# Layer-1 weight hi/lo split moved from engine passes to casting and accumulating GpSimd DMAs, with deeper weight buffering

A Trainium2 kernel in Tile, reviewed for correctness before it was run.

## The reference

~~~python
import jax, jax.numpy as jnp
from jax import lax
import numpy as np
D_MODEL = 1024
BATCH = 1
SEQ = 512
DEPTH = 2
EXPAND = 2
D_INNER = EXPAND * D_MODEL
D_POOL = D_INNER // 2
D_SB = D_INNER - D_POOL
POOL_WINDOWS = (2, 4, 8, 16)
N_POOL_GROUPS = len(POOL_WINDOWS)
POOL_GROUP = D_POOL // N_POOL_GROUPS
SB_HEAD_DIM = 64
SB_HEADS = D_SB // SB_HEAD_DIM
SB_BLOCK = 128
CONV_WIDTH = 3
D_CONV = D_INNER
D_IN_EVEN = D_POOL + 3 * D_SB + D_INNER
D_IN_ODD = 3 * D_CONV + D_INNER
N_EVEN = (DEPTH + 1) // 2
N_ODD = DEPTH // 2
EPS = 1e-6
kernel_name = "hybrid_pool_stickbreak_shortconv_adaln"
def rmsnorm(x, g):
    xf = x.astype(jnp.float32)
    y = xf * lax.rsqrt(jnp.mean(xf * xf, axis=-1, keepdims=True) + EPS)
    return (y * g.astype(jnp.float32)).astype(x.dtype)
def adaln_params(c, w, b):
    m = jax.nn.silu(c) @ w + b
    shift, scale, gate = jnp.split(m, 3, axis=-1)
    return shift[:, None, :], scale[:, None, :], gate[:, None, :]
def pool_mixer(u, w_grp, scale):
    bsz, s, _ = u.shape
    uf = u.astype(jnp.float32)
    cs = jnp.cumsum(uf, axis=1)
    pos = jnp.arange(s, dtype=jnp.float32)
    outs = []
    for gi, w in enumerate(POOL_WINDOWS):
        sl = slice(gi * POOL_GROUP, (gi + 1) * POOL_GROUP)
        cg = cs[..., sl]
        prev = jnp.pad(cg, ((0, 0), (w, 0), (0, 0)))[:, :s]
        count = jnp.minimum(pos + 1.0, float(w))[None, :, None]
        outs.append((cg - prev) / count - uf[..., sl])
    p = jnp.stack(outs, axis=2).astype(u.dtype)
    y = jnp.einsum('bsgc,gcd->bsgd', p, w_grp).reshape(bsz, s, D_POOL)
    return y * scale
def stick_breaking_attention(q, k, v):
    bsz, s, _, _ = q.shape
    qh, kh, vh = (jnp.swapaxes(t, 1, 2) for t in (q, k, v))
    inv_sqrt = 1.0 / np.sqrt(SB_HEAD_DIM).astype(np.float32)
    outs = []
    for blk in range(s // SB_BLOCK):
        q0 = blk * SB_BLOCK
        end = q0 + SB_BLOCK
        qb = qh[:, :, q0:end]
        kb = kh[:, :, :end]
        vb = vh[:, :, :end]
        z = jnp.einsum('bhqd,bhkd->bhqk', qb, kb).astype(jnp.float32) * inv_sqrt
        q_pos = jnp.arange(q0, end)[:, None]
        k_pos = jnp.arange(end)[None, :]
        causal = k_pos < q_pos
        log_fail = jnp.where(causal, -jax.nn.softplus(z), 0.0)
        after = lax.cumsum(log_fail, axis=3, reverse=True) - log_fail
        a = jnp.where(causal, jnp.exp(jax.nn.log_sigmoid(z) + after), 0.0)
        outs.append(jnp.einsum('bhqk,bhkd->bhqd', a.astype(vb.dtype), vb))
    o = jnp.concatenate(outs, axis=2)
    return jnp.swapaxes(o, 1, 2).reshape(bsz, s, SB_HEADS * SB_HEAD_DIM)
def even_mixer(h, w_in, pool_w, pool_scale, w_out):
    bsz, s, _ = h.shape
    proj = h @ w_in
    u_pool, q, k, v, gate = jnp.split(
        proj, [D_POOL, D_POOL + D_SB, D_POOL + 2 * D_SB, D_POOL + 3 * D_SB], axis=-1)
    y_pool = pool_mixer(u_pool, pool_w, pool_scale)
    shp = (bsz, s, SB_HEADS, SB_HEAD_DIM)
    y_sb = stick_breaking_attention(q.reshape(shp), k.reshape(shp), v.reshape(shp))
    y = jnp.concatenate([y_pool, y_sb], axis=-1) * jax.nn.silu(gate)
    return y @ w_out
def odd_mixer(h, w_in, conv_w, conv_b, w_out):
    s = h.shape[1]
    proj = h @ w_in
    gb, gc, u, gate = jnp.split(proj, [D_CONV, 2 * D_CONV, 3 * D_CONV], axis=-1)
    u = gc * u
    up = jnp.pad(u, ((0, 0), (CONV_WIDTH - 1, 0), (0, 0)))
    conv = conv_b + sum(up[:, j:j + s] * conv_w[j] for j in range(CONV_WIDTH))
    y = gb * conv * jax.nn.silu(gate)
    return y @ w_out
def setup_inputs(seed: int = 0) -> dict:
    key = jax.random.key(seed)
    ks = jax.random.split(key, 16)
    f32 = jnp.float32
    D = D_MODEL
    nrm = lambda k, shp, sc: jax.random.normal(k, shp, f32) * sc
    return {
        "x": nrm(ks[0], (BATCH, SEQ, D), 1.0),
        "c": nrm(ks[1], (BATCH, D), 1.0),
        "norm_g": 1.0 + nrm(ks[2], (DEPTH, D), 0.02),
        "ada_w": nrm(ks[3], (DEPTH, D, 3 * D), 0.1 * D ** -0.5),
        "ada_b": nrm(ks[4], (DEPTH, 3 * D), 0.01),
        "even_w_in": nrm(ks[5], (N_EVEN, D, D_IN_EVEN), D ** -0.5),
        "pool_w": nrm(ks[6], (N_EVEN, N_POOL_GROUPS, POOL_GROUP, POOL_GROUP), POOL_GROUP ** -0.5),
        "pool_scale": 1.0 + nrm(ks[7], (N_EVEN, D_POOL), 0.02),
        "even_w_out": nrm(ks[8], (N_EVEN, D_INNER, D), D_INNER ** -0.5),
        "odd_w_in": nrm(ks[9], (N_ODD, D, D_IN_ODD), D ** -0.5),
        "conv_w": nrm(ks[10], (N_ODD, CONV_WIDTH, D_CONV), CONV_WIDTH ** -0.5),
        "conv_b": nrm(ks[11], (N_ODD, D_CONV), 0.01),
        "odd_w_out": nrm(ks[12], (N_ODD, D_INNER, D), D_INNER ** -0.5),
        "final_g": 1.0 + nrm(ks[13], (D,), 0.02),
    }
def reference(x, c, norm_g, ada_w, ada_b, even_w_in, pool_w, pool_scale, even_w_out,
              odd_w_in, conv_w, conv_b, odd_w_out, final_g):
    for i in range(DEPTH):
        shift, scale, gate = adaln_params(c, ada_w[i], ada_b[i])
        h = rmsnorm(x, norm_g[i]) * (1.0 + scale) + shift
        j = i // 2
        if i % 2 == 0:
            y = even_mixer(h, even_w_in[j], pool_w[j], pool_scale[j], even_w_out[j])
        else:
            y = odd_mixer(h, odd_w_in[j], conv_w[j], conv_b[j], odd_w_out[j])
        x = x + ((1.0 + gate) * y).astype(x.dtype)
    return rmsnorm(x, final_g)
_drawn_inputs = setup_inputs
def setup_inputs(seed=0):
    import zlib
    import numpy as np
    out = dict(_drawn_inputs(seed))
    spreads = {}
    factors = {'ada_b': 2.971, 'pool_scale': 19.607, 'conv_b': 25.831, 'final_g': 7.533}
    for name, (base, spread) in spreads.items():
        noise = np.random.default_rng([zlib.crc32(name.encode()), seed]).standard_normal(out[name].shape)
        drawn = base * np.exp(spread * noise) if base else spread * noise
        out[name] = __import__('jax').numpy.asarray(drawn.astype(out[name].dtype))
    for name, factor in factors.items():
        out[name] = (out[name] * factor).astype(out[name].dtype)
    return out
~~~

## The kernel before

This version passed the check below.

~~~python
from contextlib import ExitStack
import concourse.bass as bass
import concourse.tile as tile
from concourse import mybir
from concourse.masks import make_identity
F32 = mybir.dt.float32
F32R = mybir.dt.float32r
AF = mybir.ActivationFunctionType
ALU = mybir.AluOpType
PSUM = bass.MemoryType.PSUM
PE = mybir.EngineType.PE
ACT = mybir.EngineType.Activation
DVE = mybir.EngineType.DVE
POOL = mybir.EngineType.Pool
SP = mybir.EngineType.SP
P = 128
S = 512
D = 1024
KT = D // P
EPS = 1e-6
WINDOWS = (2, 4, 8, 16)
PAD = 16
C_G = 0
C_B = 16
C_PS = 64
C_CW = 72
C_CB = 120
C_FG = 136
C_INV = 144
N_CST = 160
class Trunk:
    def __init__(self, ctx, tc, io):
        self.tc, self.nc, self.io = tc, tc.nc, io
        pool = lambda name, bufs, **kw: ctx.enter_context(tc.tile_pool(name=name, bufs=bufs, **kw))
        self.c1 = pool("c1", 1)
        self.wp = pool("wp", 2)
        self.yp = pool("yp", 9)
        self.ap = pool("ap", 1)
        self.tp = pool("tp", 2)
        self.pm = pool("pm", 3, space=PSUM)
        self.pz = pool("pz", 5, space=PSUM)
        self.units = []
        self.loaded = 0
        self.split_done = 0
        self.used = 0
    def t512(self, tag, n=S, bufs=2):
        return self.tp.tile([P, n], F32, tag=tag, name=tag, bufs=bufs)
    def hilo(self, hi, lo, src, eng=None, ordered=False):
        a = self.nc.scalar.copy(out=hi, in_=src)
        b = (eng or self.nc.vector).tensor_tensor(out=lo, in0=src, in1=hi.bitcast(F32), op=ALU.subtract)
        if ordered:
            self.tc.keep_in_program_order(a)
            self.tc.keep_in_program_order(b)
    def add_unit(self, src, cols=1024, lo_eng=None):
        self.units.append(dict(src=src, cols=cols, lo_eng=lo_eng, dst=None))
        return len(self.units) - 1
    def load_upto(self, n):
        while self.loaded < min(n, len(self.units)):
            u = self.units[self.loaded]
            u["raw"] = self.wp.tile([P, 1024], F32, tag="raw", name="raw", bufs=3)
            self.nc.sync.dma_start(u["raw"][:, : u["cols"]], u["src"])
            self.loaded += 1
    def split_upto(self, n, ordered=False):
        while self.split_done < min(n, len(self.units)):
            self.load_upto(self.split_done + 1)
            u = self.units[self.split_done]
            c = u["cols"]
            if u["dst"] is None:
                hi = self.wp.tile([P, 1024], F32R, tag="whi", name="whi", bufs=3)
                lo = self.wp.tile([P, 1024], F32R, tag="wlo", name="wlo", bufs=3)
            else:
                hi, lo = u["dst"]
            self.hilo(hi[:, :c], lo[:, :c], u["raw"][:, :c], u["lo_eng"], ordered)
            u["w"] = (hi, lo)
            self.split_done += 1
    def next_unit(self, ahead=2):
        i = self.used
        self.split_upto(i + 1)
        self.load_upto(i + 3)
        self.split_upto(i + 1 + ahead)
        self.load_upto(i + 4)
        self.used += 1
        return self.units[i]["w"]
    def ada_load(self, layer, part, kt, early=None):
        if early is not None:
            raw = early[:, (2 * kt + part) % 4]
        else:
            raw = self.wp.tile([P, 1024], F32, tag="araw", name="araw", bufs=3)
        self.nc.sync.dma_start(raw, self.io["ada"][layer, part * KT + kt])
        return raw
    def ada_dot(self, layer, part, kt, raw, ordered=False):
        nc = self.nc
        col = self.adacol(layer, part, kt)
        b = C_B + layer * 24 + part * KT + kt
        ins = nc.vector.tensor_tensor_reduce(
            raw, raw, self.cbc, 1.0, self.cst[:, b : b + 1], ALU.mult, ALU.add, col
        )
        if ordered:
            self.tc.keep_in_program_order(ins)
        if part == 1:
            nc.vector.scalar_tensor_tensor(
                col, col, 1.0, self.cst[:, C_G + layer * 8 + kt : C_G + layer * 8 + kt + 1], ALU.add, ALU.mult
            )
        elif part == 2:
            nc.vector.tensor_scalar_add(col, col, 1.0)
    def ada_next(self, n):
        for _ in range(min(n, len(self.ada_rest))):
            a = self.ada_rest.pop(0)
            self.ada_dot(*a, self.ada_load(*a), True)
    def adacol(self, layer, part, kt):
        i = layer * 24 + part * KT + kt
        return self.ada[:, i : i + 1]
    def square(self, kt, sl, out=None):
        sq = self.t512("t") if out is None else out
        n = sl.stop - sl.start
        self.nc.scalar.activation(sq[:, :n], self.x[kt][:, sl], AF.Square)
        return sq
    def colsum(self, ps, t, first, last):
        self.nc.tensor.matmul(ps, self.ones, t, start=first, stop=last)
    def rstd(self, ps, rs, sl):
        nc = self.nc
        n = sl.stop - sl.start
        y = rs[:, sl]
        nc.scalar.activation(y, ps, AF.Abs_reciprocal_sqrt, bias=self.eps, scale=1.0 / D)
        v = self.t512("sgp")[:, :n]
        r = self.t512("sgp")[:, :n]
        nc.scalar.activation(r, y, AF.Square)
        if n == S:
            nc.scalar.activation(v, ps, AF.Identity, bias=self.heps, scale=-0.5 / D)
        else:
            nc.vector.tensor_scalar(v, ps, -0.5 / D, -0.5 * EPS, ALU.mult, ALU.add)
        nc.vector.tensor_tensor(out=r, in0=r, in1=v, op=ALU.mult)
        nc.vector.scalar_tensor_tensor(y, r, 1.5, y, ALU.add, ALU.mult)
        return y
    def warm(self, n):
        ps = self.zbank()
        for _ in range(n):
            self.nc.tensor.matmul(ps, self.zero[:, :P], self.zero, start=True, stop=True)
    def preload_rsqrt(self, after):
        n = after.shape[0]
        self.nc.scalar.activation(self.junk[:n], after, AF.Abs_reciprocal_sqrt, bias=self.eps[:n], scale=0.0)
    def h_scale(self, layer, kt, rstd, sl):
        t = self.t512("t")[:, : sl.stop - sl.start]
        self.nc.vector.scalar_tensor_tensor(
            t, self.x[kt][:, sl], self.adacol(layer, 1, kt), rstd, ALU.mult, ALU.mult
        )
        return t
    def h_hi(self, layer, kt, t, sl):
        self.nc.scalar.activation(self.hh[kt][:, sl], t, AF.Identity, bias=self.adacol(layer, 0, kt))
    def h_lo(self, layer, kt, t, sl):
        self.nc.vector.scalar_tensor_tensor(
            self.hl[kt][:, sl], t, self.adacol(layer, 0, kt), self.hh[kt][:, sl].bitcast(F32), ALU.add, ALU.subtract
        )
    def make_h(self, layer, kt, rstd, sl):
        t = self.h_scale(layer, kt, rstd, sl)
        self.h_hi(layer, kt, t, sl)
        self.h_lo(layer, kt, t, sl)
    def mm3(self, ps, wh, wl, xh, xl, first, last):
        mm = self.nc.tensor.matmul
        mm(ps, wh, xh, start=first, stop=False)
        mm(ps, wh, xl, start=False, stop=False)
        mm(ps, wl, xh, start=False, stop=last)
    def mtile(self):
        wh, wl = self.next_unit()
        ps = self.pm.tile([P, S], F32, tag="m", name="m")
        for k in range(KT):
            c = slice(k * P, (k + 1) * P)
            self.mm3(ps, wh[:, c], wl[:, c], self.hh[k], self.hl[k], k == 0, k == KT - 1)
        return ps
    def ytile(self):
        return (
            self.yp.tile([P, S], F32R, tag="yh", name="yh"),
            self.yp.tile([P, S], F32R, tag="yl", name="yl"),
        )
    def silu_ps(self, ps, tag):
        sg = self.t512(tag)
        self.nc.scalar.activation(sg, ps, AF.Sigmoid)
        self.nc.vector.tensor_tensor(out=sg, in0=sg, in1=ps, op=ALU.mult)
        return sg
    def out_mm(self, ps, w, ys, ks, sl=slice(0, S), n=8):
        wh, wl = w
        for k in ks:
            c = slice(k * P, (k + 1) * P)
            yh, yl = ys[k]
            self.mm3(ps[:, sl], wh[:, c], wl[:, c], yh[:, sl], yl[:, sl], k == 0, k == n - 1)
    def x_add(self, layer, mt, ps, sl=slice(0, S)):
        x = self.x[mt][:, sl]
        self.nc.vector.scalar_tensor_tensor(x, ps[:, sl], self.adacol(layer, 2, mt), x, ALU.mult, ALU.add)
    def mbank(self):
        return self.pm.tile([P, S], F32, tag="m", name="m")
    def zbank(self):
        return self.pz.tile([P, S], F32, tag="z", name="zb")
    def outproj(self, layer, ys, hook=None):
        for mt in range(8):
            w = self.next_unit()
            ps = self.mbank()
            self.out_mm(ps, w, ys, range(8))
            self.x_add(layer, mt, ps)
            if hook:
                hook(mt)
    def outproj_norm(self, layer, ys, late=None):
        acc = []
        full, ha, hb = slice(0, S), slice(0, 256), slice(256, S)
        def post(mt, ps):
            self.x_add(layer, mt, ps)
            if mt == 0:
                acc.append(self.square(mt, full, self.t512("yt", bufs=1)))
            else:
                sq = self.square(mt, full)
                self.nc.vector.tensor_tensor(out=acc[0], in0=acc[0], in1=sq, op=ALU.add)
        first = 0
        if late:
            w0, w1 = self.next_unit(), self.next_unit(1)
            p0, p1 = self.mbank(), self.mbank()
            early = (0, 1, 4, 5, 6)
            self.out_mm(p0, w0, ys, early)
            late()
            self.out_mm(p1, w1, ys, early)
            for ks in ((2, 3), (7,)):
                self.out_mm(p0, w0, ys, ks)
                self.out_mm(p1, w1, ys, ks)
            post(0, p0)
            post(1, p1)
            first = 2
        for mt in range(first, 6):
            w = self.next_unit()
            ps = self.mbank()
            self.out_mm(ps, w, ys, range(8))
            post(mt, ps)
        w6, w7 = self.next_unit(), self.next_unit(4)
        p6, p7 = self.mbank(), self.mbank()
        rs = self.t512("u", S + PAD, 1)
        acc = acc[0]
        def post6(sl):
            self.x_add(layer, 6, p6, sl)
            sq = self.square(6, sl, self.t512("u0", S + PAD, 1))[:, :256]
            self.nc.vector.tensor_tensor(out=acc[:, sl], in0=acc[:, sl], in1=sq, op=ALU.add)
        def post7(sl):
            self.x_add(layer, 7, p7, sl)
            return self.square(7, sl, self.t512("u1", S + PAD, 1))[:, :256]
        def stats(sl, sq):
            ps = self.zbank()[:, :256]
            self.colsum(ps, acc[:, sl], True, False)
            self.colsum(ps, sq, False, True)
            return self.rstd(ps, rs, sl)
        self.out_mm(p6, w6, ys, range(8), ha)
        post6(ha)
        self.out_mm(p7, w7, ys, range(8), ha)
        sq = post7(ha)
        self.out_mm(p6, w6, ys, range(5), hb)
        ra = stats(ha, sq)
        self.out_mm(p6, w6, ys, range(5, 8), hb)
        post6(hb)
        self.out_mm(p7, w7, ys, range(8), hb)
        sq = post7(hb)
        return ra, lambda: stats(hb, sq)
    def qk_post(self, ps, which):
        nc = self.nc
        lo_half, hi_half = slice(0, 64), slice(64, 128)
        ap = self.ap
        if which == "q":
            qe = ap.tile([P, S], F32R, tag="qe", name="qe")
            qo = ap.tile([P, S], F32R, tag="qo", name="qo")
            nc.scalar.copy(out=qe[lo_half], in_=ps[lo_half])
            nc.scalar.copy(out=qo[hi_half], in_=ps[hi_half])
            nc.vector.tensor_tensor(out=qe[hi_half], in0=ps[lo_half], in1=qe[lo_half].bitcast(F32), op=ALU.subtract)
            nc.vector.tensor_tensor(out=qo[lo_half], in0=ps[hi_half], in1=qo[hi_half].bitcast(F32), op=ALU.subtract)
            self.q = (qe, qo)
        else:
            ks = []
            for own, oth, s in ((lo_half, hi_half, "e"), (hi_half, lo_half, "o")):
                kh = ap.tile([P, S], F32R, tag="kh" + s, name="kh" + s)
                kl = self.kl[s]
                nc.scalar.copy(out=kh[own], in_=ps[own])
                nc.scalar.copy(out=kh[oth], in_=ps[own])
                nc.vector.tensor_tensor(out=kl[own], in0=ps[own], in1=kh[own].bitcast(F32), op=ALU.subtract)
                ks.append((kh, kl))
            self.k = ks
    ZOFF = {3: 0, 2: 512, 0: 896, 1: 1024}
    TOFF = {0: 0, 1: 512, 3: 896, 2: 1024}
    def attn_z(self, par):
        nc = self.nc
        q = self.q[par]
        kh, kl = self.k[par]
        sw = self.ap.tile([P, 1280], F32, tag="s", name="s", bufs=2)
        fw = self.ap.tile([P, 1280], F32, tag="f", name="f", bufs=2)
        for blocks in ((3,), (2, 0), (1,)):
            ps = self.pz.tile([P, S], F32, tag="z", name="z")
            o0 = self.ZOFF[blocks[0]]
            for i in blocks:
                n = (i + 1) * P
                o = self.ZOFF[i] - o0
                qs = q[:, i * P : (i + 1) * P]
                nc.tensor.matmul(ps[:, o : o + n], qs, kh[:, :n], start=True, stop=False)
                nc.tensor.matmul(ps[:, o : o + n], qs, kl[:, :n], start=False, stop=True)
            w = sum((i + 1) * P for i in blocks)
            nc.scalar.activation(fw[:, o0 : o0 + w], ps[:, :w], AF.Sigmoid, scale=-0.125)
            nc.scalar.activation(sw[:, o0 : o0 + w], ps[:, :w], AF.Sigmoid, scale=0.125)
            for i in blocks:
                n = (i + 1) * P
                o = self.ZOFF[i]
                d = slice(o + i * P, o + n)
                nc.gpsimd.affine_select(
                    out=sw[:, d], in_=sw[:, d], pattern=[[-1, P]], compare_op=ALU.is_gt,
                    fill=0.0, base=0, channel_multiplier=1,
                )
                r = fw[:, o : o + n][:, ::-1]
                nc.vector.tensor_tensor_scan(r, r, self.mask[:, S - n :][:, ::-1], 1.0, ALU.mult, ALU.max)
        nc.vector.tensor_tensor(out=sw[:, :1279], in0=sw[:, :1279], in1=fw[:, 1:], op=ALU.mult)
        return sw
    def attn_t(self, sw):
        nc = self.nc
        ah = self.ap.tile([P, 1280], F32R, tag="ah", name="ah")
        al = self.ap.tile([P, 1280], F32R, tag="al", name="al")
        for cols in ((0,), (1, 3), (2,)):
            ps = self.pz.tile([P, S], F32, tag="z", name="z")
            o0 = self.TOFF[cols[0]]
            for kb in cols:
                for i in range(kb, 4):
                    so = self.ZOFF[i] + kb * P
                    do = self.TOFF[kb] + (i - kb) * P - o0
                    nc.tensor.transpose(ps[:, do : do + P], sw[:, so : so + P], self.ident)
            w = sum((4 - kb) * P for kb in cols)
            self.hilo(ah[:, o0 : o0 + w], al[:, o0 : o0 + w], ps[:, :w])
        return ah, al
    def attn_av(self, head, a):
        vs = self.vs
        ps = self.pm.tile([P, S], F32, tag="m", name="av")
        c = (head % 8) * P
        for n, t in enumerate(a):
            for kb in range(4):
                o = self.TOFF[kb]
                w = (4 - kb) * P
                self.nc.tensor.matmul(
                    ps[:, kb * P :], vs[:, kb, c : c + P], t[:, o : o + w],
                    start=(n == 0 and kb == 0), stop=(n == 1 and kb == 3),
                )
        return ps
    def av_post(self, par, ps, yt):
        nc = self.nc
        own = slice(0, 64) if par == 0 else slice(64, 128)
        oth = slice(64, 128) if par == 0 else slice(0, 64)
        nc.scalar.copy(out=yt[own], in_=ps[oth])
        nc.vector.tensor_tensor(out=yt[own], in0=ps[own], in1=yt[own], op=ALU.add)
    def v_post(self, ps, tb):
        nc = self.nc
        d = self.vs[:, tb].rearrange("p (g c) -> p g c", c=256)
        sp = ps.rearrange("p (g c) -> p g c", c=128)
        nc.scalar.copy(out=d[:, :, 0:64], in_=sp[:, :, 0:64])
        nc.scalar.copy(out=d[:, :, 192:256], in_=sp[:, :, 64:128])
        nc.vector.tensor_tensor(
            out=d[:, :, 64:128], in0=sp[:, :, 0:64], in1=d[:, :, 0:64].bitcast(F32), op=ALU.subtract
        )
        nc.vector.tensor_tensor(
            out=d[:, :, 128:192], in0=sp[:, :, 64:128], in1=d[:, :, 192:256].bitcast(F32), op=ALU.subtract
        )
    def pool_u(self, ps, j):
        nc = self.nc
        w = WINDOWS[j // 2]
        N = S + PAD
        u = self.t512("u", N, 1)
        nc.gpsimd.memset(u[:, :PAD], 0.0)
        nc.scalar.copy(out=u[:, PAD:], in_=ps)
        s, sh, n = u, 1, 0
        while sh < w:
            nx = self.t512("u%d" % (n % 2), N, 1)
            lo = 2 * sh - 1
            nc.vector.tensor_tensor(out=nx[:, lo:], in0=s[:, lo:], in1=s[:, lo - sh : N - sh], op=ALU.add)
            s, sh, n = nx, sh * 2, n + 1
        p = self.t512("t2")
        nc.vector.scalar_tensor_tensor(p, s[:, PAD:], 1.0 / w, u[:, PAD:], ALU.mult, ALU.subtract)
        inv = self.cst[:, C_INV : C_INV + w]
        nc.vector.tensor_tensor(out=s[:, PAD : PAD + w], in0=s[:, PAD : PAD + w], in1=inv, op=ALU.mult)
        nc.vector.tensor_tensor(out=p[:, :w], in0=s[:, PAD : PAD + w], in1=u[:, PAD : PAD + w], op=ALU.subtract)
        h, l = self.ytile()
        self.hilo(h, l, p)
        return h, l
    def pool_group(self, g, ps_in, sgs):
        nc = self.nc
        ys = []
        wh, wl = self.next_unit()
        for m in range(2):
            ps = self.zbank()
            for k in range(2):
                c = slice(k * 256 + m * P, k * 256 + (m + 1) * P)
                self.mm3(ps, wh[:, c], wl[:, c], ps_in[k][0], ps_in[k][1], k == 0, k == 1)
            t = self.t512("t")
            j = 2 * g + m
            nc.vector.scalar_tensor_tensor(
                t, ps, self.cst[:, C_PS + j : C_PS + j + 1], sgs[m], ALU.mult, ALU.mult
            )
            y = self.ytile()
            self.hilo(y[0], y[1], t)
            ys.append(y)
        return ys
    def run(self):
        nc, io, tc = self.nc, self.io, self.tc
        c1 = self.c1
        self.crow = self.wp.tile([P, 1024], F32, tag="araw", name="crow", bufs=3)[0:1]
        nc.sync.dma_start(self.crow, io["c"])
        self.x = [c1.tile([P, S], F32, name="x%d" % k) for k in range(KT)]
        for k in range(KT):
            nc.sync.dma_start(self.x[k], io["x"][k])
        self.ident = c1.tile([P, P], F32, name="ident")
        make_identity(nc, self.ident)
        self.ones = c1.tile([P, P], F32, name="ones")
        nc.vector.memset(self.ones, 1.0)
        self.zero = self.ap.tile([P, S], mybir.dt.bfloat16, tag="ah", name="zero")
        nc.gpsimd.memset(self.zero, 0.0)
        self.mask = c1.tile([P, S], mybir.dt.bfloat16, name="mask")
        nc.vector.memset(self.mask, 0.0)
        nc.gpsimd.affine_select(
            out=self.mask[:, S - P :], in_=self.mask[:, S - P :], pattern=[[-1, P]], compare_op=ALU.is_gt,
            fill=1.0, base=0, channel_multiplier=1,
        )
        small = c1.tile([P, 52], F32, name="small")
        self.ada, self.eps, self.heps, self.junk = small[:, :48], small[:, 48:49], small[:, 49:50], small[:, 50:51]
        nc.vector.memset(self.eps, EPS)
        nc.vector.memset(self.heps, -0.5 * EPS)
        self.cst = c1.tile([P, N_CST], F32, name="cst")
        self.cbc = c1.tile([P, D], F32, name="cbc")
        self.hh = [c1.tile([P, S], F32R, name="hh%d" % k) for k in range(KT)]
        self.hl = [c1.tile([P, S], F32R, name="hl%d" % k) for k in range(KT)]
        with tc.manual_schedule(engines={PE, SP}):
            self.layer0()
            self.layer1()
    POOLS = (6, 7, 4, 5, 2, 3, 0, 1)
    def plan_l0(self):
        io = self.io
        for k in range(KT):
            self.add_unit(io["w0s"][k], 896, self.nc.gpsimd)
        self.seq = []
        base = {"u": 0, "q": 8, "k": 16, "gp": 24, "ga": 32}
        def m(kind, j):
            self.seq.append((kind, j))
            self.add_unit(io["w0m"][base[kind] + j])
        def pg(g):
            self.seq.append(("pg", g))
            self.add_unit(io["pw"][g], 512)
        for p in range(8):
            if p:
                m("q", p), m("k", p)
                if p in (2, 4):
                    pg(self.POOLS[p - 1] // 2)
                m("ga", p)
            m("u", self.POOLS[p])
            if p == 7:
                pg(1)
            m("gp", self.POOLS[p])
            if p == 4:
                self.seq.append(("v", 1))
                for i in range(4):
                    self.add_unit(io["w0v"][i])
                self.seq.append(("out", 0))
                for mt in range(8):
                    self.add_unit(io["w0o"][mt, 0])
        pg(0)
        self.seq.append(("out", 1))
        for mt in range(8):
            self.add_unit(io["w0o"][mt, 1])
    def start(self):
        nc, io = self.nc, self.io
        full = slice(0, S)
        crow = self.crow
        sg = self.ap.tile([P, 1024], F32, tag="s", name="csg", bufs=2)[0:1]
        nc.scalar.activation(sg, crow, AF.Sigmoid)
        self.preload_rsqrt(sg[0:1, 0:1])
        nc.vector.tensor_tensor(out=crow, in0=crow, in1=sg, op=ALU.mult)
        self.warm(12)
        pc = [self.mbank() for _ in range(2)]
        for i in range(2):
            nc.tensor.matmul(pc[i], self.ones[0:1, :], crow[:, i * 512 : (i + 1) * 512], start=True, stop=True)
        ps = self.zbank()
        sqs = [self.ap.tile([P, 2, S], F32, tag="sf"[i % 2], name="sq", bufs=2) for i in range(4)]
        for k in range(KT):
            sq = self.square(k, full, sqs[k // 2][:, k % 2])
            if k in (0, 2, 4):
                acc = sq
            else:
                (nc.gpsimd if k < 4 else nc.vector).tensor_tensor(out=acc, in0=acc, in1=sq, op=ALU.add)
            if k in (1, 3, 7):
                self.colsum(ps, acc, k == 1, k == 7)
        self.warm(22)
        for i in range(2):
            nc.scalar.copy(out=self.cbc[:, i * 512 : (i + 1) * 512], in_=pc[i])
        nc.sync.dma_start(self.cst, io["cst"])
        ring = self.ap.tile([P, 4, 1024], F32, tag="vs", name="ring")
        raws = {}
        def load(part, k):
            if k < KT:
                raws[part, k] = self.ada_load(0, part, k, ring)
        def dot(part, k):
            if k < KT:
                self.ada_dot(0, part, k, raws[part, k])
        load(1, 0), load(0, 0)
        self.load_upto(1)
        load(1, 1), load(0, 1)
        self.load_upto(2)
        dot(1, 0)
        dot(0, 0)
        rstd = self.rstd(ps, self.t512("u", S + PAD, 1), full)
        pv = [self.zbank() for _ in range(4)]
        pq = [self.zbank(), self.mbank(), self.mbank()]
        for k in range(KT):
            t = self.h_scale(0, k, rstd, full)
            if k:
                dot(0, k)
            self.split_upto(k + 1)
            self.h_hi(0, k, t, full)
            dot(1, k + 1)
            self.h_lo(0, k, t, full)
            load(1, k + 2), load(0, k + 2)
            self.load_upto(k + 3)
            wh, wl = self.next_unit(0)
            f, l = k == 0, k == KT - 1
            mm = nc.tensor.matmul
            tok = [slice(tb * P, (tb + 1) * P) for tb in range(4)]
            col = [slice(512 + i * P, 512 + (i + 1) * P) for i in range(3)]
            hh, hl = self.hh[k], self.hl[k]
            for n, (h, w) in enumerate(((hh, wh), (hl, wh), (hh, wl))):
                for ps, c in zip(pv, tok):
                    mm(ps, h[:, c], w[:, :512], start=f and n == 0, stop=l and n == 2)
                for ps, c in zip(pq, col):
                    mm(ps, w[:, c], h, start=f and n == 0, stop=l and n == 2)
        return pv, pq
    def layer0(self):
        nc, io = self.nc, self.io
        self.plan_l0()
        self.plan_l1()
        with self.tc.manual_schedule(engines={ACT, DVE, POOL}):
            pv, pq = self.start()
        self.vs = self.ap.tile([P, 4, 1024], F32R, tag="vs", name="vs")
        self.kl = {}
        for e, z in (("e", slice(64, P)), ("o", slice(0, 64))):
            self.kl[e] = self.ap.tile([P, S], F32R, tag="kl" + e, name="kl" + e)
            nc.vector.memset(self.kl[e][z].bitcast(F32), 0.0)
        self.qk_post(pq[0], "q")
        self.qk_post(pq[1], "k")
        for tb in range(2):
            self.v_post(pv[tb], tb)
        sga = {0: self.silu_ps(pq[2], "sga")}
        for tb in range(2, 4):
            self.v_post(pv[tb], tb)
        self.ada_rest = [(0, 2, k) for k in range(KT)] + [(1, pt, k) for pt in range(3) for k in range(KT)]
        ya, yp, pin, sgp = {}, {}, {}, {}
        st = {}
        def tr(p, par):
            st["a"] = self.attn_t(st.pop(("s", p, par)))
        def av(p, par):
            if par == 0:
                st["yt"] = self.t512("yt", bufs=1)
            aps = self.attn_av(2 * p + par, st["a"])
            self.av_post(par, aps, st["yt"])
            if par == 1:
                t = self.t512("t")
                nc.vector.tensor_tensor(out=t, in0=st["yt"], in1=sga.pop(p), op=ALU.mult)
                ya[p] = self.ytile()
                self.hilo(ya[p][0], ya[p][1], t)
        def z(p, par):
            st[("s", p, par)] = self.attn_z(par)
        p = 0
        for kind, j in self.seq:
            if kind == "q":
                p = j
                self.qk_post(self.mtile(), "q")
                tr(j - 1, 0)
            elif kind == "k":
                self.qk_post(self.mtile(), "k")
                av(j - 1, 0)
                tr(j - 1, 1)
            elif kind == "pg":
                yp[2 * j], yp[2 * j + 1] = self.pool_group(
                    j, (pin[2 * j], pin[2 * j + 1]), (sgp[2 * j], sgp[2 * j + 1])
                )
                if j == 1:
                    tr(7, 0)
            elif kind == "ga":
                sga[j] = self.silu_ps(self.mtile(), "sga")
                z(j, 0)
            elif kind == "u":
                pin[j] = self.pool_u(self.mtile(), j)
                if p == 0:
                    z(0, 0)
                else:
                    z(p, 1)
                    av(p - 1, 1)
            elif kind == "gp":
                sgp[j] = self.silu_ps(self.mtile(), "sgp")
                if p == 0:
                    z(0, 1)
                elif p == 7:
                    av(7, 0)
                    tr(7, 1)
            elif kind == "v":
                self.vs = self.ap.tile([P, 4, 1024], F32R, tag="vs", name="vs")
                pv = [self.zbank() for _ in range(4)]
                for i in range(4):
                    self.ada_next(2)
                    wh, wl = self.next_unit()
                    for kk in range(2):
                        k = 2 * i + kk
                        wc = slice(kk * 512, (kk + 1) * 512)
                        for tb in range(4):
                            c = slice(tb * P, (tb + 1) * P)
                            self.mm3v(
                                pv[tb], self.hh[k][:, c], self.hl[k][:, c], wh[:, wc], wl[:, wc], k == 0, k == KT - 1
                            )
                for tb in range(4):
                    self.v_post(pv[tb], tb)
            else:
                if j == 0:
                    ys = [yp[i] for i in self.POOLS[:4]] + [ya[i] for i in range(4)]
                    self.outproj(0, ys, lambda mt: self.ada_next(2))
                else:
                    def late():
                        av(7, 1)
                        ys[7] = ya[7]
                        self.preload_rsqrt(st["yt"][:, 0:1])
                        vs = self.ap.tile([P, 4, 1024], F32R, tag="vs", name="vw")
                        for i in range(2):
                            self.units[self.l1_first + i]["dst"] = (vs[:, 2 * i], vs[:, 2 * i + 1])
                        self.units[self.l1_first + 3]["dst"] = tuple(
                            self.ap.tile([P, 1024], F32R, tag=t, name="vw") for t in ("ah", "al")
                        )
                    ys = [yp[i] for i in self.POOLS[4:]] + [ya[4 + i] for i in range(3)] + [None]
                    self.ra, self.second = self.outproj_norm(0, ys, late)
    def mm3v(self, ps, hh, hl, wh, wl, first, last):
        mm = self.nc.tensor.matmul
        mm(ps, hh, wh, start=first, stop=False)
        mm(ps, hh, wl, start=False, stop=False)
        mm(ps, hl, wh, start=False, stop=last)
    def plan_l1(self):
        io = self.io
        self.l1_first = len(self.units)
        for g in range(2):
            for j in range(8 * g, 8 * g + 8):
                for part in (1, 2, 3, 0):
                    self.add_unit(io["w1m"][part * 16 + j])
            for mt in range(8):
                self.add_unit(io["w1o"][mt, g])
    def layer1(self):
        nc = self.nc
        ha, hb = slice(0, 256), slice(256, S)
        ra = self.ra
        ws = [self.next_unit(0) for _ in range(4)]
        pj = [self.mbank() for _ in range(2)] + [self.zbank() for _ in range(2)]
        for half, sl in enumerate((ha, hb)):
            for k in range(KT):
                self.make_h(1, k, ra, sl)
                c = slice(k * P, (k + 1) * P)
                for (wh, wl), ps in zip(ws, pj):
                    self.mm3(ps[:, sl], wh[:, c], wl[:, c], self.hh[k][:, sl], self.hl[k][:, sl], k == 0, k == KT - 1)
                if half == 0 and k == 2:
                    rb = self.second()
                if half == 1 and k < 4 and k % 2:
                    self.split_upto(self.used + k // 2 + 1, True)
            ra = rb
        ys = []
        for j in range(16):
            get = (lambda: pj.pop(0)) if j == 0 else self.mtile
            pc = get()
            gc = self.t512("t")
            nc.scalar.copy(out=gc, in_=pc)
            pu = get()
            cu = self.t512("u", S + PAD, 1)
            nc.gpsimd.memset(cu[:, :PAD], 0.0)
            nc.vector.tensor_tensor(out=cu[:, PAD:], in0=pu, in1=gc, op=ALU.mult)
            acc = self.t512("t2")
            wc = lambda i: self.cst[:, C_CW + i * 16 + j : C_CW + i * 16 + j + 1]
            nc.vector.tensor_scalar(
                acc, cu[:, PAD:], wc(2), self.cst[:, C_CB + j : C_CB + j + 1], ALU.mult, ALU.add
            )
            for i in (1, 0):
                o = PAD - 2 + i
                nc.vector.scalar_tensor_tensor(acc, cu[:, o : o + S], wc(i), acc, ALU.mult, ALU.add)
            pg = get()
            sg = self.t512("sga")
            nc.scalar.activation(sg, pg, AF.Silu)
            pb = get()
            nc.vector.tensor_tensor(out=acc, in0=acc, in1=pb, op=ALU.mult)
            nc.vector.tensor_tensor(out=acc, in0=acc, in1=sg, op=ALU.mult)
            y = self.ytile()
            self.hilo(y[0], y[1], acc)
            ys.append(y)
            self.ada_next(1)
            if j == 7:
                self.outproj(1, ys)
                ys = []
        self.preload_rsqrt(sg[:, 0:1])
        ra, second = self.outproj_norm(1, ys)
        fg = lambda k: self.cst[:, C_FG + k : C_FG + k + 1]
        def scale(k, sl):
            x = self.x[k][:, sl]
            nc.scalar.activation(x, x, AF.Copy, scale=fg(k))
        for half, sl in enumerate((ha, hb)):
            gps = (2, 3, 4, 5, 6) if half == 0 else (3, 4, 5)
            tags = (("khe", "kho", "kle", "klo"), ("qe", "qo", "s", "f"))[half]
            o = [self.ap.tile([P, 2, 256], F32, tag=t, name="o", bufs=2 if t in "sf" else 1) for t in tags]
            for k in gps:
                scale(k, sl)
            if half:
                ra = second()
            for k in (0, 3, 1, 4, 2, 5, 6, 7):
                d, x = o[k // 2][:, k % 2], self.x[k][:, sl]
                if k in gps:
                    nc.gpsimd.tensor_tensor(out=d, in0=x, in1=ra, op=ALU.mult)
                else:
                    nc.vector.scalar_tensor_tensor(d, x, fg(k), ra, ALU.mult, ALU.mult)
            for q in range(4):
                (nc.scalar if half and q > 1 else nc.sync).dma_start(self.io["out"][half, q], o[q])
def _layout(inp):
    import numpy as np
    f = lambda n: np.asarray(inp[n])
    col = lambda a, n: a.reshape(n, P).T
    mt = lambda w, n: w.reshape(KT, P, n, P).transpose(2, 1, 0, 3).reshape(n, P, KT * P)
    a = {}
    a["x"] = f("x")[0].T.reshape(KT, P, S)
    a["c"] = f("c")
    a["ada"] = f("ada_w").transpose(0, 2, 1).reshape(2, 24, P, D)
    w0 = f("even_w_in")[0]
    v = w0[:, 3072:4096]
    sel = np.concatenate([w0[:, :3072], w0[:, 4096:]], axis=1)
    a["w0m"] = mt(sel, 40)
    a["w0s"] = np.concatenate(
        [v[:, :512], w0[:, 1024:1152], w0[:, 2048:2176], w0[:, 5120:5248]], axis=1
    ).reshape(KT, P, 896)
    a["w0v"] = v[:, 512:].reshape(4, 2, P, 512).transpose(0, 2, 1, 3).reshape(4, P, 1024)
    wo = lambda w: w.reshape(16, P, 8, P).transpose(2, 1, 0, 3)
    w0o = wo(f("even_w_out")[0])
    pools = list(Trunk.POOLS)
    order = pools[:4] + [8, 9, 10, 11] + pools[4:] + [12, 13, 14, 15]
    a["w0o"] = w0o[:, :, order].reshape(8, P, 2, 1024).transpose(0, 2, 1, 3)
    a["pw"] = f("pool_w")[0].reshape(4, 2, P, 256).transpose(0, 2, 1, 3).reshape(4, P, 512)
    a["w1m"] = mt(f("odd_w_in")[0], 64)
    a["w1o"] = wo(f("odd_w_out")[0]).reshape(8, P, 2, 1024).transpose(0, 2, 1, 3)
    inv = np.broadcast_to((1.0 / np.arange(1, 17)).astype(np.float32), (P, 16))
    a["cst"] = np.concatenate(
        [
            col(f("norm_g"), 16), col(f("ada_b"), 48), col(f("pool_scale"), 8), col(f("conv_w"), 48),
            col(f("conv_b"), 16), col(f("final_g"), 8), inv,
        ],
        axis=1,
    )
    return {k: np.ascontiguousarray(t) for k, t in a.items()}
def kernel(**inputs):
    import numpy as np
    import concourse.bacc as bacc
    from concourse.bass_utils import run_bass_kernel_spmd
    nc = bacc.Bacc("TRN2", target_bir_lowering=False, num_devices=1, dynamic_dma_scratch_size=1024)
    a = _layout(inputs)
    arrays = {"in_" + k: v for k, v in a.items()}
    io = {
        k: nc.dram_tensor("in_" + k, v.shape, mybir.dt.from_np(v.dtype), kind="ExternalInput").ap()
        for k, v in a.items()
    }
    io["out"] = nc.dram_tensor("out", (2, 4, P, 2, 256), F32, kind="ExternalOutput").ap()
    with tile.TileContext(nc) as tc:
        with ExitStack() as ctx:
            Trunk(ctx, tc, io).run()
    r = run_bass_kernel_spmd(nc, [arrays], core_ids=[0])
    o = np.asarray(r.results[0]["out"]).transpose(0, 4, 1, 3, 2)
    return np.ascontiguousarray(o).reshape(1, S, D)
~~~

## The change

From the fifth layer-1 weight unit on, the high part is produced by a GpSimd DMA that casts fp32 to float32r on the way in. The low part is produced by writing `-hi` with ScalarE and letting an accumulating DMA add the source, so `lo = w - hi`. This removes the raw staging copy and the VectorE subtraction for those units. The weight pairs get five slots per tag and the prefetch runs one unit further ahead to cover the longer DMA chain.

~~~diff
--- before.py
+++ after.py
@@ -53,33 +53,43 @@
             self.tc.keep_in_program_order(b)
     def add_unit(self, src, cols=1024, lo_eng=None):
         self.units.append(dict(src=src, cols=cols, lo_eng=lo_eng, dst=None))
         return len(self.units) - 1
+    def wpair(self):
+        return tuple(self.wp.tile([P, 1024], F32R, tag=t, name=t, bufs=5) for t in ("whi", "wlo"))
     def load_upto(self, n):
         while self.loaded < min(n, len(self.units)):
             u = self.units[self.loaded]
+            if self.loaded >= self.by_dma:
+                u["w"] = u["dst"] or self.wpair()
+                self.nc.gpsimd.dma_start(u["w"][0][:, : u["cols"]], u["src"])
+                self.loaded += 1
+                continue
             u["raw"] = self.wp.tile([P, 1024], F32, tag="raw", name="raw", bufs=3)
             self.nc.sync.dma_start(u["raw"][:, : u["cols"]], u["src"])
             self.loaded += 1
     def split_upto(self, n, ordered=False):
         while self.split_done < min(n, len(self.units)):
             self.load_upto(self.split_done + 1)
             u = self.units[self.split_done]
             c = u["cols"]
-            if u["dst"] is None:
-                hi = self.wp.tile([P, 1024], F32R, tag="whi", name="whi", bufs=3)
-                lo = self.wp.tile([P, 1024], F32R, tag="wlo", name="wlo", bufs=3)
-            else:
-                hi, lo = u["dst"]
+            if self.split_done >= self.by_dma:
+                hi, lo = u["w"]
+                self.nc.scalar.activation(lo[:, :c], hi[:, :c].bitcast(F32), AF.Copy, scale=-1.0)
+                self.nc.gpsimd.dma_start(lo[:, :c], u["src"], accum_op=ALU.add)
+                self.split_done += 1
+                continue
+            hi, lo = u["dst"] or self.wpair()
             self.hilo(hi[:, :c], lo[:, :c], u["raw"][:, :c], u["lo_eng"], ordered)
             u["w"] = (hi, lo)
             self.split_done += 1
     def next_unit(self, ahead=2):
         i = self.used
         self.split_upto(i + 1)
         self.load_upto(i + 3)
-        self.split_upto(i + 1 + ahead)
-        self.load_upto(i + 4)
+        far = i + 1 + ahead >= self.by_dma
+        self.split_upto(i + 1 + ahead + far)
+        self.load_upto(i + 4 + far)
         self.used += 1
         return self.units[i]["w"]
     def ada_load(self, layer, part, kt, early=None):
         if early is not None:
@@ -631,8 +641,9 @@
         mm(ps, hl, wh, start=False, stop=last)
     def plan_l1(self):
         io = self.io
         self.l1_first = len(self.units)
+        self.by_dma = self.l1_first + 4
         for g in range(2):
             for j in range(8 * g, 8 * g + 8):
                 for part in (1, 2, 3, 0):
                     self.add_unit(io["w1m"][part * 16 + j])
~~~

## The check

The check is the build for the chip, then a run in the instruction-level simulator with its race detector on. The run must end, and the outputs must be finite and agree with the reference within bounds. The ways it can end:

A. it passes
B. a data race: two accesses to the same memory (SBUF, PSUM or DRAM) that nothing orders, a PSUM bank conflict among them
C. a semaphore race: a wait that different increments can meet, or an increment or clear that is not ordered with a wait and can change what the wait sees
D. deadlock or hang: instructions wait on each other for ever, whether the build finds the cycle, the simulator stops, or the run times out
E. NaN or inf turns up in an output or on the way
F. wrong values: finite, but they differ from the reference by more than the check allows
G. a read of memory that was never written or still holds another tile's data, or an access out of bounds
H. the build refuses the kernel: no space, an operand or instruction that the hardware rules do not allow, or a check of the builder such as low-precision accumulation
I. the chip stops the program with an error

## The review, before the run

**SBUF space (least trusted).** `wpair` raises `whi` and `wlo` from `bufs=3` to `bufs=5`. Each slot is `[P, 1024]` of 4-byte elements, 4 KiB per partition, so the change adds 4 × 4 KiB = 16 KiB. Nothing else shrinks: `raw` keeps `bufs=3` and `araw` keeps `bufs=3`.

All SBUF pools are entered in one `ExitStack` and live for the whole kernel, so their sizes add. Per partition, before the change:

- `c1`: `x`, `hh`, `hl` are 16 KiB each, `cbc` is 4 KiB, and `ident`, `ones`, `mask`, `small`, `cst` take about 2.8 KiB. Total 54.8 KiB.
- `wp`: `raw`, `araw`, `whi`, `wlo` at 12 KiB each. Total 48 KiB.
- `yp`: `yh` and `yl`, 9 × 2 KiB each. Total 36 KiB.
- `ap`: `s` and `f` 10 KiB each, `ah` and `al` 5 KiB each, six 2 KiB q/k tiles, `vs` 16 KiB. Total 58 KiB.
- `tp`: `t`, `sgp`, `t2`, `sga` at 4 KiB each, `yt` 2 KiB, and `u`, `u0`, `u1` at 2112 bytes each. Total 24.2 KiB.

That sums to about 221.0 KiB. The Trainium skill's SBUF page gives 224 KiB active per partition on trn2, less the DMA-descriptor scratch. The kernel sets `dynamic_dma_scratch_size=1024`, which leaves 223 KiB, so the old version fitted with about 2 KiB to spare.

The new `wp` is 64 KiB and the total is about 237.0 KiB. That is about 14 KiB over, and over 224 KiB even with no scratch at all. Tags do not share space by lifetime. The code itself borrows tags by hand for that reason (`ring` and `vw` in `vs`, `zero` in `ah`, `csg` in `s`).

**SWDGE scratch.** The old kernel issued no GpSimd DMA, so a 1 KiB scratch was harmless. Now every late unit issues two. A plain 128-partition transfer with one contiguous run per partition needs about 9 descriptors per engine per side. At 16 bytes each, 1 KiB holds about 64 if the ring is laid out per engine. That is plausible but thin, and a second possible refusal.

**Cast and accumulate rules.** The skill's DMA page reserves casts and accumulation for GpSimd, and both new calls use `nc.gpsimd.dma_start`. The second combines fp32 to float32r with `accum_op=ALU.add`. No line shown proves that the builder accepts this pair.

**Ordering of `hi` and `lo`.** The cast DMA writes `hi`. `activation(lo, hi, AF.Copy, scale=-1.0)` reads it and writes `lo`, and the accumulating DMA then updates `lo`. The matmuls read both. All of these are tile accesses, so Tile draws the dependences. No two accumulates write the same tile. Safe.

**Slot order and deadlock.** `far` adds one to both the split and load limits. At `next_unit` for unit i, loading reaches i+4, so units i..i+4 hold five slots. The slot for i+4 belonged to i-1, whose matmuls are issued earlier. At the layer boundary, `next_unit(4)` splits through `l1_first+4`. Units 0, 1 and 3 of layer 1 use `dst`, so only w6, w7, unit 2 and unit 4 hold pair slots. Safe.

**Indices.** `by_dma` is set in `plan_l1`, which `layer0` calls before `start` consumes units. The first four layer-1 units, the only ones with `dst`, keep the old path. `load_upto` sets `u["w"]` before `split_upto` reads it. Safe.

**Uninitialised reads.** Late units have 1024 columns and every write covers `:c`. The accumulate's destination is fully written by the activation. Safe.

**PSUM.** No bank or accumulation flag changes.

**Numerics.** `-hi` is exact in float32r, and `src - hi` is the same residual as before. Any float32r rounding of `lo` is also as before. Safe.

The space suspicion is one that no line of code closes.

A 6%, B 1%, C 1%, D 2%, E 0.5%, F 1.5%, G 1%, H 86%, I 1%.

Forecast: H

## The result

The version was refused by the build.

~~~text
ValueError: Not enough space for pool "tp" with 24.1875 kb per partition, max_allocated=0 in MemoryType.SB. There was 10 kb per partition left
  Pool allocated at kernel.py:34
  line 769, in kernel: with ExitStack() as ctx:
~~~

## The repair

A later version passed the same check. Against the failing version:

~~~diff
--- before.py
+++ after.py
@@ -41,6 +41,7 @@
         self.pz = pool("pz", 5, space=PSUM)
         self.units = []
         self.loaded = 0
+        self.far_pairs = 0
         self.split_done = 0
         self.used = 0
     def t512(self, tag, n=S, bufs=2):
@@ -55,12 +56,17 @@
         self.units.append(dict(src=src, cols=cols, lo_eng=lo_eng, dst=None))
         return len(self.units) - 1
     def wpair(self):
-        return tuple(self.wp.tile([P, 1024], F32R, tag=t, name=t, bufs=5) for t in ("whi", "wlo"))
+        return tuple(self.wp.tile([P, 1024], F32R, tag=t, name=t, bufs=3) for t in ("whi", "wlo"))
+    def wpair_far(self):
+        self.far_pairs += 1
+        if self.far_pairs % 5 < 3:
+            return self.wpair()
+        return tuple(self.ap.tile([P, 1280], F32R, tag=t, name="w" + t, bufs=2) for t in "sf")
     def load_upto(self, n):
         while self.loaded < min(n, len(self.units)):
             u = self.units[self.loaded]
             if self.loaded >= self.by_dma:
-                u["w"] = u["dst"] or self.wpair()
+                u["w"] = u["dst"] or self.wpair_far()
                 self.nc.gpsimd.dma_start(u["w"][0][:, : u["cols"]], u["src"])
                 self.loaded += 1
                 continue
~~~

## Which parts matter

Each of these was run through the same check:

- only the part of the repair at lines 44 to 44 (from `self.split_done = 0`) of the failing version: was refused by the build, as before
- only the part of the repair at lines 58 to 58 (from `return tuple(self.wp.tile([P, 1024], F32R, tag=t, name=t, bufs=5) for `) of the failing version: passed the check

## Why

**The fault.** The new helper allocates its pair with `self.wp.tile([P, 1024], F32R, tag=t, name=t, bufs=5)` for both `whi` and `wlo`. The earlier code used `bufs=3` for each. A slot is 1024 four-byte elements, 4 KiB per partition, so two more slots on two tags add 16 KiB to `wp`. No other pool or tag was made smaller.

**The arithmetic.** The five SBUF and two PSUM pools are opened in one `ExitStack` and stay open for the whole kernel. Each SBUF pool therefore needs its own region. Per partition, after the change:

- `c1`: about 54.8 KiB.
- `wp`: `raw` and `araw` at 12 KiB each, `whi` and `wlo` at 20 KiB each. Total 64 KiB.
- `yp`: 2 × 9 × 2 KiB = 36 KiB.
- `ap`: 58 KiB.
- `tp`: `t`, `sgp`, `t2`, `sga` at 4 KiB each, `yt` at 2 KiB, and `u`, `u0`, `u1` at 2112 bytes each. Total 24.1875 KiB.

The first four come to about 212.8 KiB. `tp` is the last SBUF pool in `__init__`, so it is the one that finds no room. The tool asks for exactly `24.1875 kb` and says `There was 10 kb per partition left`. By these printed figures the shortfall is about 14 KiB, less than the 16 KiB just added. The pool named in the message was not changed by the diff; the growth is in `wp`.

The 10 KiB agrees with a limit near 223 KiB, that is 224 KiB less the 1 KiB of `dynamic_dma_scratch_size=1024`. The exact limit and its rounding are not printed.

**What the repair does.** Setting the slots back to `bufs=3` in `wpair` returns 16 KiB. About 26 KiB is then free for a pool of 24.1875 KiB, which leaves about 2 KiB. The run with only the part of the repair at this line passed the check. It is a cure, because the allocation really becomes smaller.

The line `self.far_pairs = 0` alone was refused as before, since it allocates nothing.

The call to `wpair_far` in `load_upto` is not needed for the check, because the part with the `bufs=3` line passes without it, and nothing else calls that method. The method and its call restore the depth without new space. Of every five late pairs, three come from `whi`/`wlo` and two from tags `s` and `f` of `ap`. Those tags already hold two `[P, 1280]` slots each, so their size does not grow.

**What else the runs settle.** The version with only the part at line 58 keeps the casting DMA, the `accum_op=ALU.add` DMA, the 1 KiB scratch and the `far` prefetch. It passed, so none of these is refused or wrong under this check. It also shows that five slots are not needed to avoid a deadlock; in that run three sufficed.

**Not settled.** No run shows whether three slots cost time against five, or whether the borrowed `s`/`f` slots win it back. `bufs=4` was not run. It would need 8 KiB less than the failing version, and the shortfall is about 14 KiB, so by the same sum it would still be refused.

## On a chip

The fault would stand on a chip as well: the Trainium skill's page "SBUF — State Buffer" gives 224 KiB of backed memory per partition on trn2, with an unbacked address hole above it, and this layout needs about 237 KiB. The build stopped first, so no program existed to run; what an access in the hole would do is not shown.

## The review in hindsight

The review was right. The deciding step was to add up every tag of every SBUF pool instead of judging the new DMA path alone: "The new `wp` is 64 KiB and the total is about 237.0 KiB. That is about 14 KiB over". The tool's figures give 24.1875 − 10 = 14.1875 KiB short. The review's 24.2 KiB for `tp` also matches.

It also saw that the old version had only "about 2 KiB to spare", which made even one added 4 KiB slot decisive, and that tags do not share space by lifetime, with the hand-made borrowings in `vs`, `ah` and `s` as evidence.

Its two other suspicions of a build refusal, the thin SWDGE scratch and the cast combined with accumulation, were left open and weighted below the space sum. The run with only the part at line 58 passed with both in place, so neither was a fault under this check.

One small slip did not affect the forecast. The review calls the first four layer-1 units "the only ones with `dst`", while its own paragraph on slot order correctly lists units 0, 1 and 3.

## What to carry to other kernels

When a change raises `bufs`, multiply the added slots by the slot size and the number of tags, then add up all pools that are open at once against the partition's capacity less the DMA scratch. The build names the pool that no longer fits, which may be one the change never touched. A kernel that already borrows slots by hand probably has little room left; deeper prefetch can then borrow idle slots of an existing tag, as this repair does with `s` and `f`.
